# A change to a kernel

A Trainium2 kernel in raw Bass. Each change is traced through the code before it is run; then its result is given, and at the end why.

## The inputs

From the reference program:

~~~python
D_MODEL = 1024
BATCH = 1
SEQ = 256
DEPTH = 2
GRID_W = 64
CTX_LEN = 256
QBLK = 128
ROPE_THETA = 10000.0
EPS = 1e-6
NEG = -1e30
DH = 64
N_BRANCH = 4
BR_WIDTH = 8 * DH
H_A = 8
Q_LORA = 256
KV_LORA = 128
NOPE_A = 64
ROPE_A = 32
V_A = 64
H_B = 8
KV_B = 2
WINDOW = 128
H_C = 8
KH_MAX = 8
KW = 16
H_D = 8
KV_D = 2
D_FF = 256 * (-(-8 * D_MODEL // (3 * 256)))
MOD_CHUNKS = 6
IN_SPLITS = (
    ('a_cq', Q_LORA), ('a_ckv', KV_LORA), ('a_kr', ROPE_A),
    ('b_q', H_B * DH), ('b_k', KV_B * DH), ('b_v', KV_B * DH),
    ('c_q', H_C * DH), ('c_k', H_C * DH), ('c_v', H_C * DH),
    ('d_q', H_D * DH), ('d_k', KV_D * DH), ('d_v', KV_D * DH),
    ('gate', N_BRANCH * D_MODEL),
)
IN_COLS = sum(w for _, w in IN_SPLITS)
kernel_name = 'hybrid_gated_mixer_dit'
_drawn_inputs = setup_inputs
def setup_inputs(seed: int = 0) -> dict:
    key = jax.random.key(seed)
    ks = jax.random.split(key, 23)
    f32 = jnp.float32
    def nrm(k, shape, std):
        return jax.random.normal(k, shape, f32) * std
    def gain(k, n):
        return 1.0 + 0.05 * jax.random.normal(k, (DEPTH, n), f32)
    L = DEPTH
    return {
        'x': nrm(ks[0], (BATCH, SEQ, D_MODEL), 1.0),
        'c': nrm(ks[1], (BATCH, D_MODEL), 1.0),
        'ctx': nrm(ks[2], (BATCH, CTX_LEN, D_MODEL), 1.0),
        'c_ctx': nrm(ks[3], (D_MODEL,), 1.0),
        'w_mod': nrm(ks[4], (L, D_MODEL, MOD_CHUNKS * D_MODEL), 0.5 * D_MODEL ** -0.5),
        'b_mod': nrm(ks[5], (L, MOD_CHUNKS * D_MODEL), 0.02),
        'g_pre_mix': gain(ks[6], D_MODEL),
        'g_post_mix': gain(ks[7], D_MODEL),
        'g_pre_ffn': gain(ks[8], D_MODEL),
        'g_post_ffn': gain(ks[9], D_MODEL),
        'w_in': nrm(ks[10], (L, D_MODEL, IN_COLS), D_MODEL ** -0.5),
        'g_a_q': gain(ks[11], Q_LORA),
        'g_a_kv': gain(ks[12], KV_LORA),
        'w_a_uq': nrm(ks[13], (L, Q_LORA, H_A * (NOPE_A + ROPE_A)), Q_LORA ** -0.5),
        'w_a_ukv': nrm(ks[14], (L, KV_LORA, H_A * (NOPE_A + V_A)), KV_LORA ** -0.5),
        'sink_b': nrm(ks[15], (L, H_B), 0.5),
        'rpb_c': nrm(ks[16], (L, H_C, 2 * KH_MAX - 1, 2 * KW - 1), 0.2),
        'g_d_q': gain(ks[17], DH),
        'g_d_k': gain(ks[18], DH),
        'w_branch': nrm(ks[19], (L, N_BRANCH, BR_WIDTH, D_MODEL), BR_WIDTH ** -0.5),
        'w_out': nrm(ks[20], (L, D_MODEL, D_MODEL), D_MODEL ** -0.5),
        'w_ffn_in': nrm(ks[21], (L, D_MODEL, 2 * D_FF), D_MODEL ** -0.5),
        'w_ffn_out': nrm(ks[22], (L, D_FF, D_MODEL), D_FF ** -0.5),
    }
def setup_inputs(seed=0):
    import zlib
    import numpy as np
    out = dict(_drawn_inputs(seed))
    spreads = {}
    factors = {'g_pre_mix': 3.043,
     'g_post_ffn': 2.845,
     'g_a_q': 8.0,
     'g_a_kv': 4.893,
     'sink_b': 64.0,
     'rpb_c': 6.678,
     'g_d_q': 8.0,
     'g_d_k': 8.0}
    for name, (base, spread) in spreads.items():
        noise = np.random.default_rng([zlib.crc32(name.encode()), seed]).standard_normal(out[name].shape)
        drawn = base * np.exp(spread * noise) if base else spread * noise
        out[name] = jnp.asarray(drawn.astype(out[name].dtype))
    for name, factor in factors.items():
        out[name] = (out[name] * factor).astype(out[name].dtype)
    return out
~~~

## The kernel

This version passes the check below. Parts that the changes do not touch are left out, as marked.

~~~python
from contextlib import ExitStack
import numpy as np
import concourse.bass as bass
from concourse import mybir
ALU = mybir.AluOpType
ACT = mybir.ActivationFunctionType
F32 = mybir.dt.float32
F32R = mybir.dt.float32r
AX_X = mybir.AxisListType.X
P = 128
DEPTH, D, SEQ, CTX, DFF, DH = 2, 1024, 256, 256, 2816, 64
NTOK = SEQ + CTX
KT = D // P
GRID = 64
# ... lines 15 to 18 left out
DA = NOPE + ROPE
# ... lines 20 to 22 left out
for _n, _w in WIDTHS:
    OFF[_n] = sum(w for _, w in WIDTHS[:len(OFF)])
FT = DFF // P
# ... lines 26 to 33 stand in the diff
MOD0_POOL, MOD0_DVE = 2 * P, 11 * P
ROWS = 85
CONST = {}
# ... lines 37 to 40 left out
NFIRST, NKEPT, NCONST = CONST['power'][1], CONST['halves'][1], CONST['maskB'][1]
O_HI, O_LO, Q_AT, K_AT, V_AT, PT_AT = 0, 8192, 16384, 18432, 20480, 22528
ARENA = PT_AT + 4096
# ... lines 44 to 50 stand in the diff
RINGS = {'acc': 3, 'raw': 3, 'tmp': 2, 'fil': 2, 'gate': 8, 'Q': 2, 'K': 2, 'V': 2, 'S': 2, 'P': 2, 'Pn': 2, 'T': 1,
         'PT': 2, 'pv': 1, 'w': W_RING, 'load': L_RING, 'merge': 1, 'bias': 2, 'tab': 2, 'small': 2, 'mod': 2}
SIGNALS = {
# ... lines 54 to 71 left out
class ModPlan:
    def __init__(self, p):
        self.p, self.owed, self.todo, self.per = p, 0.0, [], MOD_COLS // P
        self.fresh, self.free_after, self.layer = 0, None, 0
        for l, chunks in ((0, range(MOD0 // P, 48, self.per)), (1, range(0, 48, self.per))):
            for ch in chunks:
                self.todo += [('modw', (l, ch), j) for j in range(KT // 2)] + [('modsum', (l, ch), 0)]
# ... lines 79 to 81 left out
    def rest(self, l):
        while self.todo and self.todo[0][1][0] <= l:
            self.some(1)
        self.p.mods_done.append([key for kind, key, _ in self.p.steps if kind == 'modw'][-1])
    def some(self, rate):
        p, first = self.p, True
        self.owed += rate
        while self.todo and self.todo[0][1][0] == self.layer and self.owed >= 1:
            kind, key, j = self.todo[0]
            if kind == 'modsum' and not first:
                break
            self.todo.pop(0)
            self.owed -= 1
            first = False
            l, ch = key
            sides = 2 if l == 0 or ch < 16 else 1
            if kind == 'modw':
                if self.fresh:
                    p.mod_after[key, j] = self.free_after
                    self.fresh -= 1
# ... lines 102 to 108 stand in the diff
                    p.step('coef', (0, 1 if ch < 24 else 2))
class Plan:
    def __init__(self):
        self.steps, self.tile = [], {}
        self.slot, self.freed, self.users = {}, {}, {r: [] for r in RINGS}
        self.kgen, self.last_main, self.before = {}, None, {}
        self.mod_after, self.mods_done = {}, []
        self.loads, self.lo, self.on_pool = [], {}, set()
    def step(self, kind, key, **facts):
        self.steps.append((kind, key, facts))
    def take(self, ring, key, *frees):
        users = self.users[ring]
        n = RINGS[ring]
        self.slot[ring, key] = len(users) % n
        self.freed[ring, key] = users[-n] if len(users) >= n else ()
        users.append(frees)
    def gemm(self, key, pieces, src, kt_of, rows, n, frees, need=(), ring='acc'):
        self.take(ring, key, *frees)
        self.tile[key] = dict(pieces=pieces, src=src, kt=kt_of, rows=rows, n=n, need=need, ring=ring)
        out = []
        for j, _ in enumerate(pieces):
            out.append(('mm', (key, j), {}))
        return out
def win_pieces(l, name, c0, cols=P, halves=None):
    starts = [OFF[name] + h * DH for h in halves] if halves else [OFF[name] + c0]
    return [dict(w='w_in', l=l, row=4 * j, nk=4, cols=cols, starts=starts) for j in range(2)]
def build_plan():
    p = Plan()
    S = p.steps
# ... lines 138 to 153 left out
        for kt in range(KT + 1):
# ... lines 155 to 161 left out
        for kt in range(KT + 1):
# ... lines 163 to 173 left out
    for kt in range(KT):
# ... lines 175 to 188 left out
    mods = ModPlan(p)
    mods.enter(0, ('coef', 'coef_ready', (0, 0)))
    for l in range(DEPTH):
        last = l == DEPTH - 1
        nq = SEQ if last else NTOK
# ... lines 194 to 197 left out
        def proj(name, key, n, c0=0, cols=P, halves=None, frees=(), need=None):
# ... lines 199 to 228 left out
        units = [('A', h, [h]) for h in range(8)] + [('B', j, [j, j + 4]) for j in range(4)] \
            + [('C', j, [2 * j, 2 * j + 1]) for j in range(4)] + [('D', j, [j, j + 4]) for j in range(4)]
        kgen, items, of_unit = {}, [], []
        for b, j, heads in units:
            u = (l, b, j)
            kgen[u] = (l, b, 0) if b in 'BD' else u
            mine = []
            for h in heads:
                mine += [(u, h, 'x', 0), (u, h, 'x', 1)] + ([] if last else [(u, h, 'c', 0)])
            items += mine
            of_unit.append(mine)
        last_item = {}
# ... lines 241 to 255 stand in the diff
                if kind == 'D':
                    p.take('fil', key, ('stat_sum', key))
                    p.step('evacsq', key, rows=(0, rows), n=n)
            def stat():
                p.take('acc', ('stat', key), ('stat_mean', key))
                p.step('stat', key, srcs=[key], nh=2, dim=DH, n=n)
            def gain():
# ... lines 263 to 265 left out
            def rotate():
                t = 'A' if kind == 'A' else 'B'
                p.take('acc', ('rot', key), ('rope_sin', key))
                p.step('rot', key, rows=rows, t=t, normed=kind == 'D')
                p.take('tmp', ('rope', key), ('roped', key))
                p.step('rope', key, rows=rows, t=t)
            def store():
# ... lines 273 to 284 stand in the diff
                p.take('raw', key, ('v_turned', key))
                p.step('evac', key, rows=(P - wide, P), n=NTOK)
            def turn():
                p.take('acc', ('vtr', key), ('v_lo', key))
                p.step('vtr', key, wide=wide)
            def store():
# ... lines 291 to 298 stand in the diff
            qfree = ('scores', last_item[u])
            kfree = ('scores', last_item['K', gen])
            vfree = ('pv_done', last_item['K', gen][:3])
            if b == 'A':
                key, qkey = (l, 'A', 'kv', j), (l, 'A', 'q', j)
                def kv():
                    S.extend(p.gemm(key, [dict(w='ukv', l=l, h=j)], 'ckv', lambda _: range(1), P, NTOK,
                                    [('op_lo', key), ('raw_ready', key)], {0: [('op_lo', ckv)]}))
                def kstore():
                    p.take('K', gen, kfree)
                    p.step('qks', key, src='acc', rows=(0, NOPE), n=NTOK, dst=('K', gen))
                qs = chain(qkey, 'A', nq, lambda: p.gemm(
# ... lines 311 to 317 stand in the diff
            done = 'op_lo' if b == 'C' else 'rawsq_ready' if b == 'D' else 'raw_ready'
            qkey, nkey, vkey = ((l, b, x, j) for x in 'qkv')
            qs = chain(qkey, b, nq, lambda: proj(low + '_q', qkey, nq, c0=j * P, halves=halves,
                                                 frees=[(done, qkey)]), 'Q', u, qfree, g=(l, 83))
            if gen != u and j:
                return qs
            ks = chain(nkey, b, NTOK, lambda: proj(low + '_k', nkey, NTOK, c0=own, frees=[(done, nkey)]),
                       'K', gen, kfree, g=(l, 84))
            vs = v_chain(vkey, gen, vfree, P, lambda: proj(low + '_v', vkey, NTOK, c0=own,
                                                           frees=[('raw_ready', vkey)]))
            if b == 'C':
                return ks + qs + vs
            if b == 'B':
                return ks[:3] + qs[:2] + [ks[3], qs[2]] + vs[:3] + [qs[3], ks[4], vs[3], qs[4], vs[4]]
            return ks[:3] + qs[:2] + [ks[3], qs[2], ks[4], vs[0], vs[1], ks[5], vs[2], qs[3], ks[6], qs[4], vs[3], qs[5],
                                      vs[4], qs[6]]
        def bias_steps(u, i):
            if i == 0:
                p.take('bias', u, ('scores', last_item[u]))
            p.take('tab', (u, i), ('bias_full', (u, i)))
            p.step('tab', (u, i))
            p.step('bias', (u, i), l=l)
        def emit(item_no):
            k = item_no
            if 1 <= k <= len(items):
                if items[k - 1][0][1] == 'B':
                    p.step('sinksum', items[k - 1])
                p.step('den', items[k - 1])
            if 2 <= k < len(items) + 2:
                it2 = items[k - 2]
                g = it2[:3]
                if it2[3] == 0:
                    p.take('PT', g, ('pv_done', g))
                p.take('T', it2, ('pt_lo', it2))
                p.step('tr', it2)
                p.step('trs', it2)
            if k < len(items):
                it = items[k]
                p.take('S', it, ('exp_done', it))
                p.take('P', it, ('prob_ready', it))
                p.take('Pn', it, ('p_turned', it))
                p.take('small', it, ('prob_ready', it))
                p.step('sc', it)
                p.step('mx', it)
        def emit_pv(k):
            if 2 <= k < len(items) + 2 and (items[k - 2][2] == 'c' or items[k - 2][3] == 1):
                g = items[k - 2][:3]
# ... lines 365 to 454 stand in the diff
        p.step('ms', (l, KT - 1), n=nq)
        def output(name, nmo, pieces_of, src, kts, need):
# ... lines 457 to 503 left out
        post(nmf, l, 1, nq, (l + 1, 'pre_mix') if not last else None)
    for tt in range(SEQ // P):
        for half in range(2):
            p.take('acc', ('tout', tt, half), ('out_copied', (tt, half)))
# ... lines 508 to 514 stand in the diff
        p.take('w', key, ('piece_used', key))
    order, done, first = [], 0, 0
    for st in S:
# ... lines 518 to 523 left out
    p.steps = order
    at = {(kind, key): i for i, (kind, key, _) in enumerate(order)}
    mod_keys = [key for kind, key, _ in order if kind == 'modw']
    loads = [(at['split', use[i - L_RING]] if i >= L_RING else -1, 0, 'piece', key) for i, key in enumerate(use)]
    for i, key in enumerate(mod_keys):
# ... lines 529 to 534 left out
    p.loads = [(what, key) for _, _, what, key in sorted(loads, key=lambda v: v[:2])]
    return p
def build(nc, x, c, ctx, c_ctx, w_mod, b_mod, g_pre_mix, g_post_mix, g_pre_ffn, g_post_ffn, w_in, g_a_q, g_a_kv,
          w_a_uq, w_a_ukv, sink_b, bias_rows, g_d_q, g_d_k, w_branch, w_out, w_ffn_in, w_ffn_out, consts, out):
    plan = build_plan()
    steps, tile = plan.steps, plan.tile
    weights = dict(w_in=w_in, w_mod=w_mod, w_branch=w_branch, w_out=w_out, w_ffn_in=w_ffn_in, w_ffn_out=w_ffn_out)
    count, total = {}, {}
    for kind, key, f in steps:
# ... lines 544 to 547 left out
    for what, key in plan.loads:
# ... lines 549 to 559 left out
    with ExitStack() as es:
        def sb(name, shape, dt=F32):
            return es.enter_context(nc.sbuf_tensor(name, shape, dt))
        sem = {name: es.enter_context(nc.semaphore(name)) for name in total}
        load_sem = [es.enter_context(nc.semaphore(f"load{k}")) for k in range(L_RING)]
        mod_load = [es.enter_context(nc.semaphore(f"mod_load{k}")) for k in range(RINGS['mod'])]
# ... lines 566 to 577 left out
        H = sb("H", [P, KT, NTOK])
        U = [sb(f"U{a}", [P, KT, NTOK], F32R) for a in ('hi', 'lo')]
        with ExitStack() as start:
            mod0_w = start.enter_context(nc.sbuf_tensor("mod0_w", [P, KT, MOD0], F32))
            mod0_acc = start.enter_context(nc.sbuf_tensor("mod0_acc", [P, 2, MOD0_DVE], F32))
# ... lines 583 to 593 stand in the diff
        w_ring = sb("w_ring", [P, W_RING, 2, PIECE], F32R)
# ... lines 595 to 600 stand in the diff
        mask_r = sb("mask_r", [P, 512], F32R)
        mod_ring1 = Y[:, P_AT:P_AT + RINGS['mod'] * 2 * MOD_COLS].rearrange("p (r k m) -> p r k m", k=2, m=MOD_COLS)
# ... lines 603 to 605 left out
        mod_sums1 = flat[:, 0:2 * MOD_COLS].rearrange("p (s m) -> p s m", s=2)
        par = sb("par", [P, DEPTH, ROWS])
        sc = sb("sc", [P, 2, KT])
        mod = sb("mod", [P, DEPTH, 48, 2])
# ... lines 610 to 612 left out
        stat = sb("stat", [P, 3, 8])
# ... lines 614 to 618 left out
        def acc(key):
            return bank[6] if ('merge', key) in plan.slot else bank[plan.slot['acc', key]]
        def s_bank(it):
            return bank[3 + plan.slot['S', it]]
        def t_bank(it):
# ... lines 624 to 634 stand in the diff
        def gate_tile(key):
            l, dt, _ = key
            return H[:, dt, 0:NTOK] if l == 0 else H[:, dt, SEQ:NTOK]
# ... lines 638 to 641 left out
        def prob(ring, it):
            at = (P_AT if ring == 'P' else PN_AT) + plan.slot[ring, it] * NTOK
            return Y[:, at:at + NTOK]
        def z(at, n=NTOK):
# ... lines 646 to 648 left out
        def staged(ring, gen, part):
            at = {'Q': Q_AT, 'K': K_AT, 'V': V_AT}[ring] + (2 * plan.slot[ring, gen] + part) * NTOK
# ... lines 651 to 653 left out
        def bias_r(u, i, part):
            at = BIAS_AT[plan.slot['bias', u]] + (2 * i + part) * 384
            return z(at, 384)
        def operand(src, part, kt, n):
# ... lines 658 to 664 stand in the diff
            s = w_ring[:, plan.slot['w', key], part, :]
            cols = {'uq': DA, 'ukv': P}.get(pc['w'], pc.get('cols'))
            return s[:, kt * cols:(kt + 1) * cols]
# ... lines 668 to 679 left out
        def split_places(eng, key, f):
            r0, r1 = f['rows']
            n = f['n']
            ring, gen = f['dst']
            if f['src'] == 'acc':
                eng.wait_ge(sem['piece_used'], count['piece_used', last_piece(key)])
                src = acc(key)[r0:r1, 0:n]
            else:
                ready = 'roped' if ('roped', key) in count else 'normed'
                eng.wait_ge(sem[ready], count[ready, key])
                src = raw(key)[r0:r1, 0:n]
# ... lines 691 to 702 left out
        def pt_places(it, part):
# ... lines 704 to 706 left out
            dst = pt(it[:3], part)[:, 0:2, :].rearrange("p k (t q) -> p k t q", t=2)
            return dst, t_bank(it)[:, :].rearrange("p (t k q) -> p k t q", t=2, k=2)
        def v_column(u, h):
# ... lines 710 to 716 stand in the diff
        block = es.enter_context(nc.Block())
        @block.sync
        def _(sp):
            sp.dma_start(crows[0:8, 0, :], c.rearrange("b (k p) -> (b k) p", p=P)).then_inc(s_c, 16)
            sp.dma_start(crows[8:16, 0, :], c_ctx.rearrange("(k p) -> k p", p=P)).then_inc(s_c, 16)
            sp.dma_start(C[:, 0:NFIRST], consts[:, 0:NFIRST]).then_inc(s_first, 16)
# ... lines 723 to 743 left out
            sp.dma_start(C[:, NFIRST:], consts[:, NFIRST:NKEPT]).then_inc(s_const, 16)
            sp.dma_start(wide[:, :], consts[:, NKEPT:]).then_inc(s_const, 16)
            for what, key in plan.loads:
# ... lines 747 to 750 left out
                if what == 'back':
                    sp.wait_ge(sem['gate_mul'], count['gate_mul', (0, key, 3)])
                    sp.dma_start(H[:, key, :], h_kept[:, key, :]).then_inc(s_back, 16)
                    continue
                if what == 'mod':
# ... lines 756 to 758 left out
                    if key in plan.mod_after:
                        _, name, k_ = plan.mod_after[key]
# ... lines 761 to 769 left out
                done = load_sem[plan.slot['load', key]]
                l = pc['l']
                if pc['w'] == 'uq':
                    h = pc['h']
                    sp.dma_start(dst.rearrange("p (k m) -> p k m", k=2),
                                 w_a_uq[l, :, h * DA:(h + 1) * DA].rearrange("(k p) m -> p k m", p=P)).then_inc(done, 16)
                elif pc['w'] == 'ukv':
                    h = pc['h']
                    sp.dma_start(dst, w_a_ukv[l, :, h * P:(h + 1) * P]).then_inc(done, 16)
                else:
# ... lines 780 to 782 left out
                    for i, c0 in enumerate(pc['starts']):
                        sp.dma_start(dst.rearrange("p (k m) -> p k m", k=pc['nk'])[:, :, i * m:(i + 1) * m],
                                     w[r0:r0 + pc['nk'] * P, c0:c0 + m].rearrange("(k p) m -> p k m", p=P))\
                            .then_inc(done, 16)
            for tt in range(SEQ // P):
                sp.wait_ge(sem['out_copied'], count['out_copied', (tt, 1)])
                sp.dma_start(out[0, tt * P:(tt + 1) * P, :], Y[:, tt * D:(tt + 1) * D]).then_inc(s_out, 16)
            sp.wait_ge(s_out, 16 * (SEQ // P))
        n_rows = 16 * DEPTH * 12
        @block.gpsimd
        def _(pool):
            for kind, key, f in steps:
# ... lines 795 to 828 left out
                        ins = pool.tensor_scalar(fil[:, plan.slot['fil', k2], r], tmp[:, plan.slot['tmp', k2], r],
                                                 is_ab(f['l'], 2 * f['which'])[:, kt, side:side + 1],
                                                 shift(f['l'], f['which'], kt, side), ALU.mult, ALU.add)
# ... lines 832 to 862 left out
                elif kind == 'gacc':
                    l, dt, n = key
                    pool.wait_ge(sem['gate_mul'], count['gate_mul', key])
                    if n == 1:
                        pool.wait_ge(sem['gate_mul'], count['gate_mul', (l, dt, 0)])
                    else:
                        pool.wait_ge(sem['gate_acc'], count['gate_acc', (l, dt, n - 1)])
                    a = macc((l, dt))[:, 0:f['n']]
                    pool.tensor_tensor(a, a, fil[:, plan.slot['fil', ('gate', key)], 0:f['n']],
                                       ALU.add).then_inc(sem['gate_acc'], 1)
# ... lines 873 to 876 left out
                    pool.tensor_tensor(operand('hid', 1, key[1], n), fil[:, plan.slot['fil', ('ffn', key)], 0:n],
                                       operand('hid', 0, key[1], n).bitcast(F32),
                                       ALU.subtract).then_inc(sem['hid_lo'], 1)
        @block.scalar
        def _(act):
            for kind, key, f in steps:
# ... lines 883 to 899 left out
                elif kind == 'sq':
                    nm, kt = key
                    n = f['n']
                    act.wait_ge(sem[f['made'][0]], count[f['made']])
# ... lines 904 to 906 left out
                    src = H[:, kt, 0:n] if f['what'] == 'H' else acc(('y', key))[:, 0:n]
                    act.activation(dst, src, ACT.Square).then_inc(sem['sq_done'], 1)
                elif kind == 'yev':
                    act.wait_ge(sem['piece_used'], count['piece_used', last_piece(('y', key))])
                    if key == ((0, 'post_ffn'), 0):
                        act.wait_ge(sem['mod_acc'], count['mod_acc', plan.mods_done[1]])
                    act.activation(y_tile(key[1])[:, 0:f['n']], acc(('y', key))[:, 0:f['n']],
                                   ACT.Copy).then_inc(sem['y_ready'], 1)
                elif kind == 'apA':
# ... lines 916 to 918 left out
                    act.wait_ge(sem['coef_ready'], count['coef_ready', (f['l'], 2 * f['which'])])
# ... lines 920 to 925 left out
                elif kind in ('evac', 'evacsq'):
                    r0, r1 = f['rows']
                    n = f['n']
                    act.wait_ge(sem['piece_used'], count['piece_used', last_piece(key)])
                    src = acc(key)[r0:r1, 0:n]
                    if kind == 'evac':
                        for name, k_ in plan.freed['raw', key]:
                            act.wait_ge(sem[name], count[name, k_])
                        act.activation(raw(key)[r0:r1, 0:n], src, ACT.Copy).then_inc(sem['raw_ready'], 1)
# ... lines 935 to 943 left out
                elif kind == 'vs':
# ... lines 945 to 947 left out
                    dst, src = v_places(key, f, 0)
                    act.activation(dst, src, ACT.Copy).then_inc(sem['v_hi'], 1)
# ... lines 950 to 956 left out
                elif kind == 'bias':
                    u, i = key
# ... lines 959 to 965 stand in the diff
                    sm = small[:, plan.slot['small', key]]
                    act.wait_ge(sem['negmax_ready'], count['negmax_ready', key])
                    for name, k_ in plan.freed['P', key]:
# ... lines 969 to 976 left out
                elif kind == 'trs':
                    act.wait_ge(sem['p_turned'], count['p_turned', key])
                    for name, k_ in plan.freed['PT', key[:3]]:
                        act.wait_ge(sem[name], count[name, k_])
                    dst, src = pt_places(key, 0)
# ... lines 982 to 989 stand in the diff
                    n = f['n']
                    act.wait_ge(sem['piece_used'], count['piece_used', last_piece(('gate', key))])
                    for name, k_ in plan.freed['gate', key]:
# ... lines 993 to 995 left out
                    act.activation(gate_tile(key)[:, 0:n], acc(('gate', key))[:, 0:n],
                                   ACT.Tanh, scale=0.5).then_inc(sem['gate_tanh'], 1)
                elif kind == 'ms':
                    l, dt = key
                    n = f['n']
                    act.wait_ge(sem['gate_acc'], count['gate_acc', (l, dt, 3)])
                    act.activation(operand('M', 0, dt, n), macc(key)[:, 0:n], ACT.Copy, scale=0.5)\
                        .then_inc(sem['m_hi'], 1)
                elif kind == 'fsig':
                    n = f['n']
                    act.wait_ge(sem['piece_used'], count['piece_used', last_piece(('fa', key))])
# ... lines 1007 to 1015 left out
                elif kind == 'tout':
                    tt, half = key
                    act.wait_ge(sem['out_turned'], count['out_turned', key])
                    at = tt * D + half * 512
# ... lines 1020 to 1022 left out
        def _(dve):
            for kind, key, f in steps:
# ... lines 1025 to 1061 left out
                elif kind == 'modw':
# ... lines 1063 to 1066 left out
                    for i in range(2):
                        kt = 2 * j + i
                        if kt:
                            dve.wait_ge(sem['mod_first' if i else 'mod_acc'], count['mod_acc', key] - 1 + i)
# ... lines 1071 to 1078 left out
                        ins.then_inc(sem['mod_acc' if i else 'mod_first'], 1)
# ... lines 1080 to 1092 left out
                                      ALU.add).then_inc(sem['mod_ready'], 1)
                elif kind == 'coef':
                    l, g = key
                    dve.wait_ge(sem['mod_ready'], count['mod_ready', (l, (0 if l == 0 else 14, 22, 46)[g])])
# ... lines 1097 to 1140 left out
                    dve.tensor_tensor(U[1][:, kt, 0:n], fil[:, plan.slot['fil', ('ap', nm, kt)], 0:n],
                                      U[0][:, kt, 0:n].bitcast(F32), ALU.subtract).then_inc(sem['ap_lo'], 1)
# ... lines 1143 to 1247 left out
                    dve.tensor_tensor(lo, src, hi.bitcast(F32), ALU.subtract).then_inc(sem['o_lo'], 1)
                elif kind == 'gmul':
# ... lines 1250 to 1252 left out
                    dve.wait_ge(sem['piece_used'], count['piece_used', last_piece(('up', key))])
# ... lines 1254 to 1259 left out
                    dve.scalar_tensor_tensor(out=dst, in0=gate_tile(key)[:, 0:n], scalar=1.0,
                                             in1=acc(('up', key))[:, 0:n], op0=ALU.add,
                                             op1=ALU.mult).then_inc(sem['gate_mul'], 1)
# ... lines 1263 to 1269 left out
                elif kind == 'fsig':
# ... lines 1271 to 1273 left out
                    dve.tensor_tensor(t, t, acc(('fa', key))[:, 0:n], ALU.mult).then_inc(sem['ffn_silu'], 1)
                elif kind == 'fh':
                    n = f['n']
                    dve.wait_ge(sem['ffn_silu'], count['ffn_silu', key])
                    dve.wait_ge(sem['piece_used'], count['piece_used', last_piece(('fb', key))])
                    for name, k_ in plan.freed['fil', ('ffn', key)]:
                        dve.wait_ge(sem[name], count[name, k_])
                    dve.tensor_tensor(fil[:, plan.slot['fil', ('ffn', key)], 0:n],
                                      tmp[:, plan.slot['tmp', ('ffn', key)], 0:n], acc(('fb', key))[:, 0:n],
                                      ALU.mult).then_inc(sem['ffn_h'], 1)
        @block.tensor
        def _(pe):
# ... lines 1286 to 1290 left out
            for kind, key, f in steps:
# ... lines 1292 to 1299 left out
                elif kind == 'xin':
# ... lines 1301 to 1304 left out
                    for tt in range(NTOK // P):
                        at = tt * D + key * P
                        ins = pe.transpose(acc(('xin', key))[:, tt * P:(tt + 1) * P], Y[:, at:at + P], ident)
                    ins.then_inc(sem['xin_turned'], 1)
                elif kind == 'mm':
# ... lines 1310 to 1317 left out
                    kts = list(g['kt'](j))
                    lastp = j == len(g['pieces']) - 1
                    pe.wait_ge(sem['w_hi'], count['w_hi', key])
                    pe.wait_ge(sem[plan.lo[key]], count[plan.lo[key], key])
# ... lines 1322 to 1325 left out
                    ins.then_inc(sem['piece_used'], 1)
# ... lines 1327 to 1335 left out
                elif kind == 'mod0sum':
                    pe.wait_ge(sem['mod0_pool'], KT)
                    pe.wait_ge(sem['mod0_dve'], KT)
                    for c0 in range(MOD0_DVE // P):
                        for side in range(2):
                            ins = pe.matmul(mod0_bank[:, 2 * c0 + side:2 * c0 + side + 1],
                                            mod0_acc[:, side, c0 * P:(c0 + 1) * P], const('ones'), start=True,
# ... lines 1343 to 1349 stand in the diff
                        for side in range(f['sides']):
                            ins = pe.matmul(mod_bank(key)[:, 2 * c0 + side:2 * c0 + side + 1],
                                            mod_sum(key[0], side)[:, c0 * P:(c0 + 1) * P], const('ones'), start=True,
# ... lines 1353 to 1388 left out
                elif kind == 'rot':
# ... lines 1390 to 1392 left out
                    ready = 'normed' if f['normed'] else 'raw_ready'
                    pe.wait_ge(sem[ready], count[ready, key])
# ... lines 1395 to 1405 left out
                elif kind == 'sc':
# ... lines 1407 to 1410 left out
                    pe.wait_ge(sem['op_lo'], count['op_lo', (l, 'A', 'kv', j) if b == 'A' else (l, b, 'k', gen[2])])
# ... lines 1412 to 1523 left out
def kernel(**inputs):
# ... lines 1525 to 1528 left out
    for name in _INS:
# ... lines 1530 to 1532 left out
        args.append(nc.dram_tensor(f"in_{name}", a.shape, mybir.dt.from_np(a.dtype), kind="ExternalInput").ap())
    arrays["in_consts"] = constant_table()
    args.append(nc.dram_tensor("in_consts", (P, NCONST), F32, kind="ExternalInput").ap())
# ... lines 1536 to 1539 left out
~~~

## The check

Each version is built for the chip and then run in the instruction-level simulator with its race detector on. The run must end, and the outputs must be finite and agree with the reference within bounds. A version can fail by a data race, a semaphore race, a deadlock, NaN or inf, wrong values, a read of memory that it has not written, or a refusal by the build. The simulator fills memory that was never written with NaN and refuses most reads of bytes that still belong to an earlier tile.

## Change 1, to the kernel above

~~~diff
--- before.py
+++ after.py
@@ -26,8 +26,9 @@
 PIECE = 512
 W_RING = 5
 L_RING = 4
-EX_AT = (1, 3, 3, 3)
-MOD_RATE = (1.45, 2.0)
+EX_AFTER = 1000
+PV_AFTER = 5000
+MOD_RATE = 0.92
 AHEAD = 4
 MOD_COLS = 256
 MOD0 = 16 * P
@@ -44,7 +45,8 @@
 M_HI, M_LO = Q_AT, Q_AT + KT * NTOK
 H_HI, H_LO = 0, FT * NTOK
 CQ_HI, CQ_LO, CKV_HI, CKV_LO = O_HI + 6144, O_HI + 7168, O_LO + 6144, O_LO + 6656
-BIAS_AT = (O_HI, O_LO)
+BIAS_AT = (O_HI + 4096, O_LO + 4096)
+BIAS = 4 * 384
 QUARTER = 4 * NTOK
 RAW_AT, P_AT, PN_AT, BT_AT = 0, 1536, 2560, 3584
 FARENA = 4096
@@ -102,7 +104,7 @@
                 p.take('mod', (key, j), ('mod_acc', (key, j)))
                 p.step('modw', (key, j), sides=sides)
             else:
-                p.take('acc' if l else 'pv', ('mod', key), ('mod_ready', key))
+                p.take('acc', ('mod', key), ('mod_ready', key))
                 p.step('modsum', key, sides=sides)
                 p.step('modadd', key, first=ch, chunks=self.per, sides=sides)
                 if l == 0 and ch + self.per in (24, 48):
@@ -241,15 +243,17 @@
         for it in items:
             last_item[it[0]] = it
             last_item['K', kgen[it[0]]] = it
-        def pieces_then(make):
+        def piece_cost(n, kts=4):
+            return 3 * kts * n
+        TURN = 4 * 256
+        def pieces_then(make, cost, count=2):
             steps = []
             def first():
                 steps.extend(make())
                 S.append(steps.pop(0))
-            return first, lambda: S.append(steps.pop(0))
+            return [(cost, first)] + [(cost, lambda: S.append(steps.pop(0)))] * (count - 1)
         def chain(key, kind, n, make, ring, gen, free, rows=P, g=None):
-            first, rest = pieces_then(make)
-            out = [first] if kind == 'A' else [first, rest]
+            out = pieces_then(make, piece_cost(n, 2), 1) if kind == 'A' else pieces_then(make, piece_cost(n))
             def evac():
                 p.take('raw', key, ('op_hi', key), ('op_lo', key))
                 p.step('evac', key, rows=(0, rows), n=n)
@@ -273,12 +277,12 @@
                 p.take(ring, gen, free)
                 p.step('qks', key, src='acc' if kind == 'C' else 'raw', rows=(0, rows), n=n, dst=(ring, gen))
             if kind != 'C':
-                out.append(evac)
+                out.append((0, evac))
             if kind == 'D':
-                out += [stat, gain]
+                out += [(2 * n, stat), (4 * n, gain)]
             if kind != 'C':
-                out.append(rotate)
-            return out + [store]
+                out.append((TURN, rotate))
+            return out + [(0, store)]
         def v_chain(key, gen, free, wide, make=None):
             out = []
             def evac():
@@ -291,8 +295,8 @@
                 p.take('V', gen, free)
                 p.step('vs', key, wide=wide, dst=gen)
             if make:
-                out += list(pieces_then(make))
-            return out + [evac, turn, store]
+                out += pieces_then(make, piece_cost(NTOK))
+            return out + [(0, evac), (TURN, turn), (0, store)]
         def projection(u):
             _, b, j = u
             gen = kgen[u]
@@ -311,7 +315,7 @@
                     qkey, [dict(w='uq', l=l, h=j)], 'cq', lambda _: range(2), DA, nq, [('raw_ready', qkey)],
                     {0: [('op_lo', cq[1]), ('op_lo', cq[0])]}), 'Q', u, qfree, rows=DA)
                 vs = v_chain(key, gen, vfree, DH)
-                return [qs[0], kv, qs[1], vs[0], kstore, qs[2], vs[1], qs[3], vs[2]]
+                return [qs[0], (piece_cost(NTOK, 1), kv), qs[1], vs[0], (0, kstore), qs[2], vs[1], qs[3], vs[2]]
             low = b.lower()
             halves = [j, j + 4] if b in 'BD' else None
             own = j * P if b == 'C' else 0
@@ -365,90 +369,140 @@
                 p.take('pv', g, ('o_lo', g))
                 p.step('pv', g)
                 p.step('ov', g)
-        class Merge:
-            def __init__(self):
-                self.todo = [(0, dt * per // 8, f) for dt in range(KT) for f in self.gate(dt, 0)]
-                for n in range(1, 4):
-                    for dt in range(KT):
-                        self.todo += [(n, n * per + 2, f) for f in self.up(dt, n - 1, 'merge') + self.gate(dt, n)]
-            def gate(self, dt, n):
-                k = (l, dt, n)
-                def gate():
-                    S.extend(p.gemm(('gate', k), [dict(w='w_in', l=l, row=4 * j, nk=4, cols=P,
+        per = len(items) // 4
+        def gate(dt, n):
+            k = (l, dt, n)
+            steps = []
+            def first():
+                steps.extend(p.gemm(('gate', k), [dict(w='w_in', l=l, row=4 * j, nk=4, cols=P,
                                                        starts=[OFF['gate'] + n * D + dt * P]) for j in range(2)],
                                     'U', lambda j: range(4 * j, 4 * j + 4), P, nq, [('gate_tanh', k)], ring='merge'))
-                def sig():
-                    p.take('gate', k, ('gate_mul', k))
-                    p.step('gsig', k, n=nq)
-                return [gate, sig]
-            def up(self, dt, n, ring):
-                k = (l, dt, n)
-                end = items[(n + 1) * per - 1][:3]
-                def up():
-                    S.extend(p.gemm(('up', k), [dict(w='w_branch', l=l, b=n, row=0, nk=4, cols=P, starts=[dt * P])],
-                                    'O', lambda _: range(4 * n, 4 * n + 4), P, nq, [('gate_mul', k)],
-                                    {0: [('o_lo', end)]}, ring=ring))
-                def mul():
-                    if n:
-                        p.take('fil', ('gate', k), ('gate_acc', k))
-                    p.step('gmul', k, n=nq)
-                    if n:
-                        p.step('gacc', k, n=nq)
-                return [up, mul]
-            def left(self, n):
-                return self.todo and self.todo[0][0] < n
-            def advance(self):
-                self.todo.pop(0)[2]()
-        per = len(items) // 4
-        merge = Merge()
-        def merge_some(*which):
-            if not merge.todo or merge.todo[0][2].__name__ not in which or slot < merge.todo[0][1]:
-                return
-            merge.advance()
+                S.append(steps.pop(0))
+            def sig():
+                p.take('gate', k, ('gate_mul', k))
+                p.step('gsig', k, n=nq)
+            return [(piece_cost(nq), first), (piece_cost(nq), lambda: S.append(steps.pop(0))), (0, sig)]
+        def up(dt, n):
+            k = (l, dt, n)
+            end = items[(n + 1) * per - 1][:3]
+            def first():
+                S.extend(p.gemm(('up', k), [dict(w='w_branch', l=l, b=n, row=0, nk=4, cols=P, starts=[dt * P])],
+                                'O', lambda _: range(4 * n, 4 * n + 4), P, nq, [('gate_mul', k)],
+                                {0: [('o_lo', end)]}))
+            def mul():
+                if n:
+                    p.take('fil', ('gate', k), ('gate_acc', k))
+                p.step('gmul', k, n=nq)
+                if n:
+                    p.step('gacc', k, n=nq)
+            return [(piece_cost(nq), first), (0, mul)]
+        class Filler:
+            def __init__(self):
+                self.todo, self.late = [], []
+            def flush(self):
+                while self.late:
+                    self.late.pop(0)()
+            def piece(self):
+                cost, make = self.todo.pop(0)
+                make()
+                self.flush()
+                while self.todo and not self.todo[0][0]:
+                    self.late.append(self.todo.pop(0)[1])
+                return cost
+        fill = Filler()
+        def base_cost(k):
+            c = 0
+            if k < len(items):
+                c += 3 * NTOK if items[k][2] == 'x' else 6 * CTX
+            if 2 <= k < len(items) + 2:
+                c += TURN
+                if items[k - 2][2] == 'c' or items[k - 2][3] == 1:
+                    c += 12 * SEQ if items[k - 2][2] == 'x' else 6 * SEQ
+            return c
+        def spread_over(micro, slots):
+            whole, gone, out = sum(c for c, _ in micro), 0, [[] for _ in range(slots)]
+            for c, make in micro:
+                at = min(slots - 1, int((gone + c / 2) * slots / whole))
+                out[at].append((c, make))
+                gone += c
+            return out
+        def levels(forced, work):
+            lo, hi = 0, sum(forced) + work
+            for _ in range(60):
+                mid = (lo + hi) / 2
+                lo, hi = (mid, hi) if sum(max(0, mid - f) for f in forced) < work else (lo, mid)
+            return [max(0, lo - f) for f in forced]
+        def run_slot(k, micro, owed):
+            emit(k)
+            spent, ex, pv, turn = 0, k >= len(items), False, 0
+            if l == 0:
+                mods.some(MOD_RATE)
+            micro = list(micro)
+            while micro or (fill.todo and owed >= fill.todo[0][0] / 2):
+                more = fill.todo and owed >= fill.todo[0][0] / 2
+                if micro and (not micro[0][0] or not more or turn == 0):
+                    cost, make = micro.pop(0)
+                    make()
+                    if cost:
+                        fill.flush()
+                        turn = 1
+                else:
+                    cost, turn = fill.piece(), 0
+                    owed -= cost
+                spent += cost
+                if not ex and spent >= EX_AFTER:
+                    p.step('ex', items[k])
+                    ex = True
+                if ex and not pv and spent >= PV_AFTER:
+                    emit_pv(k)
+                    pv = True
+            if not ex:
+                p.step('ex', items[k])
+            if not pv:
+                emit_pv(k)
+            fill.flush()
+            return owed
         p.kgen.update(kgen)
-        for micro in projection((l, 'A', 0)):
+        fill.todo = gate(0, 0) + gate(1, 0)
+        for cost, micro in projection((l, 'A', 0)):
+            if cost == TURN:
+                fill.piece()
             micro()
+        while fill.todo:
+            fill.piece()
+        fill.flush()
+        n_slots = len(items) + 3
+        micros, bias_at = [[] for _ in range(n_slots)], {}
         at_item = 0
         for un, mine in enumerate(of_unit):
-            micro = []
             if un + 1 < len(units):
                 u2 = (l, *units[un + 1][:2])
-                micro = projection(u2)
-            keep = micro.pop() if micro and len(micro) > 7 or micro and units[un + 1][0] == 'A' else None
-            put = 0
-            for i in range(len(mine)):
-                slot = at_item + i
-                ex_at = EX_AT[slot // per]
-                if l == 0 and slot == 2 * per:
-                    mods.rest(0)
-                emit(slot)
-                merge_some('sig', 'mul')
-                if l == 0 and slot < 2 * per:
-                    mods.some(MOD_RATE[slot // per])
-                upto = -(-len(micro) * (i + 1) // len(mine))
-                if len(mine) - i <= 2 and un + 1 < len(units) and units[un + 1][0] == 'C':
-                    while merge.left(2):
-                        merge.advance()
-                    bias_steps(u2, i - len(mine) + 2)
-                for m_no, m in enumerate(micro[put:upto]):
-                    if m_no == ex_at:
-                        p.step('ex', mine[i])
-                    m()
-                if upto - put <= ex_at:
-                    p.step('ex', mine[i])
-                put = upto
-                emit_pv(at_item + i)
-                merge_some('gate', 'up')
-                if keep and i == len(mine) - 1:
-                    keep()
+                micros[at_item:at_item + len(mine)] = spread_over(projection(u2), len(mine))
+                if units[un + 1][0] == 'C':
+                    for i in range(2):
+                        bias_at[at_item + len(mine) - 2 + i] = (u2, i)
             at_item += len(mine)
-        for i in range(2):
-            emit(at_item + i)
-            emit_pv(at_item + i)
-        while merge.left(4):
-            merge.advance()
+        forced = [base_cost(k) + sum(c for c, _ in micros[k]) for k in range(n_slots)]
+        for n in range(4):
+            a, b = n * per + 3 if n else 0, (n + 1) * per + 3
+            if n == 0:
+                fill.todo += [step for dt in range(2, KT) for step in gate(dt, 0)]
+            else:
+                fill.todo += up(0, n - 1) + up(1, n - 1)
+                for dt in range(KT):
+                    fill.todo += gate(dt, n) + (up(dt + 2, n - 1) if dt + 2 < KT else [])
+            quota, owed = levels(forced[a:b], sum(c for c, _ in fill.todo)), 0
+            for k in range(a, b):
+                if k in bias_at:
+                    bias_steps(*bias_at[k])
+                owed = run_slot(k, micros[k], owed + quota[k - a])
+            while fill.todo:
+                fill.piece()
+            fill.flush()
+        if l == 0:
+            mods.rest(0)
         for dt in range(KT):
-            for stage in merge.up(dt, 3, 'acc'):
+            for _, stage in up(dt, 3):
                 stage()
             if dt:
                 p.step('ms', (l, dt - 1), n=nq)
@@ -508,7 +562,7 @@
             p.step('tout', (tt, half))
     use = [key for kind, key, _ in S if kind == 'mm']
     for key in use:
-        if key[0][0] not in ('gate', 'up', 'y', 'fa', 'fb'):
+        if key[0][0] not in ('gate', 'up', 'y', 'fa', 'fb') or key[0][0] == 'gate' and key[0][1][0] == 0:
             p.on_pool.add(key)
         p.lo[key] = 'w_lo_pool' if key in p.on_pool else 'w_lo_dve'
         p.take('load', key, (p.lo[key], key))
@@ -583,11 +637,9 @@
             mod0_product = start.enter_context(nc.sbuf_tensor("mod0_product", [P, 2, MOD0_POOL], F32))
         with ExitStack() as over:
             parts = [over.enter_context(nc.sbuf_tensor(name, shape, F32)) for name, shape in (
-                ('under0', [P, 2 * QUARTER]), ('mod_place0', [P, RINGS['mod'], 2, MOD_COLS]),
-                ('under1', [P, QUARTER - RINGS['mod'] * 2 * MOD_COLS]), ('merge_sum0', [P, 4, NTOK]),
-                ('under2', [P, 2 * QUARTER]), ('mod_place1', [P, 2, MOD_COLS]), ('under3', [P, QUARTER - 2 * MOD_COLS]),
-                ('merge_sum1', [P, 4, NTOK]))]
-        merge_sum, mod_places = (parts[3], parts[7]), (parts[1], parts[5])
+                ('under0', [P, 2 * QUARTER + BIAS]), ('mod_place0', [P, 2, MOD_COLS]), ('merge_sum0', [P, 4, NTOK]),
+                ('under1', [P, 2 * QUARTER + BIAS]), ('mod_place1', [P, 2, MOD_COLS]), ('merge_sum1', [P, 4, NTOK]))]
+        merge_sum, mod_places = (parts[2], parts[5]), (parts[1], parts[4])
         Z = sb("Z", [P, ARENA], F32R)
         Y = sb("Y", [P, FARENA])
         load_ring = sb("load_ring", [P, L_RING, PIECE])
@@ -595,6 +647,7 @@
         tmp = sb("tmp", [P, 2, NTOK])
         fil = sb("fil", [P, 2, NTOK])
         wide = sb("wide", [P, NTOK])
+        mod_sums0 = sb("mod_sums0", [P, 2, MOD_COLS])
         tab = sb("tab", [P, 2, 384])
         C = sb("C", [P, NKEPT])
         ident_r = sb("ident_r", [P, P], F32R)
@@ -624,11 +677,11 @@
             return bank[5]
         pv_bank, mod0_bank = bank[7], bank[4]
         def mod_w(key):
-            return (mod_ring1 if key[0][0] else mod_places[0])[:, plan.slot['mod', key]]
+            return mod_ring1[:, plan.slot['mod', key]] if key[0][0] else mod_places[plan.slot['mod', key]][:, :, :]
         def mod_sum(l, side):
-            return (mod_sums1 if l else mod_places[1])[:, side, :]
+            return (mod_sums1 if l else mod_sums0)[:, side, :]
         def mod_bank(key):
-            return acc(('mod', key)) if key[0] else pv_bank
+            return acc(('mod', key))
         def raw(key):
             at = RAW_AT + plan.slot['raw', key] * NTOK
             return Y[:, at:at + NTOK]
@@ -658,7 +711,7 @@
             if src == 'U':
                 return U[part][:, kt, 0:n]
             at = {'cq': (CQ_HI, CQ_LO), 'ckv': (CKV_HI, CKV_LO), 'O': (O_HI, O_LO), 'M': (M_HI, M_LO),
-                  'hid': (H_HI, H_LO)}[src][part] + (kt % 12 if src == 'O' else kt) * NTOK
+                  'hid': (H_HI, H_LO)}[src][part] + (kt % 8 if src == 'O' else kt) * NTOK
             return z(at, n)
         def w_slice(key, part, kt):
             pc = tile[key[0]]['pieces'][key[1]]
@@ -710,7 +763,7 @@
             return {'A': 0, 'B': h // 4 * DH, 'C': h % 2 * DH, 'D': h // 4 * DH}[u[1]]
         def o_places(g):
             u, h, side = g
-            i = 'ABCD'.index(u[1]) % 3 * 4 + h // 2
+            i = 'ABCD'.index(u[1]) % 2 * 4 + h // 2
             r0 = h % 2 * DH
             t0 = 0 if side == 'x' else SEQ
             return (o_tile(0, i)[r0:r0 + DH, t0:t0 + SEQ], pv_bank[0:DH, 0:SEQ], o_tile(1, i)[r0:r0 + DH, t0:t0 + SEQ])
@@ -959,7 +1012,6 @@
                     act.wait_ge(sem['bias_full'], count['bias_full', key])
                     for name, k_ in plan.freed['bias', u]:
                         act.wait_ge(sem[name], count[name, k_])
-                    act.wait_ge(sem['piece_used'], count['piece_used', (('up', (u[0], KT - 1, 0)), 0)])
                     act.activation(bias_r(u, i, 0), Y[:, BT_AT:BT_AT + 384], ACT.Copy).then_inc(sem['bias_hi'], 1)
                 elif kind == 'ex':
                     u, h = key[0], key[1]
@@ -982,8 +1034,9 @@
                     act.activation(dst, src, ACT.Copy).then_inc(sem['pt_hi'], 1)
                 elif kind == 'ov':
                     act.wait_ge(sem['pv_done'], count['pv_done', key])
-                    if key[0] == (0, 'C', 0):
-                        act.wait_ge(sem['mod_acc'], count['mod_acc', plan.mods_done[0]])
+                    if key[0][1:] in (('C', 0), ('D', 0)):
+                        done = ('up', (key[0][0], KT - 1, 'CD'.index(key[0][1])))
+                        act.wait_ge(sem['piece_used'], count['piece_used', (done, 0)])
                     dst, src, _ = o_places(key)
                     act.activation(dst, src, ACT.Copy).then_inc(sem['o_hi'], 1)
                 elif kind == 'gsig':
@@ -1343,7 +1396,7 @@
                                             stop=True, skip_group_check=True)
                     ins.then_inc(sem['mod0_sum'], 1)
                 elif kind == 'modsum':
-                    for name, k_ in plan.freed['acc' if key[0] else 'pv', ('mod', key)]:
+                    for name, k_ in plan.freed['acc', ('mod', key)]:
                         pe.wait_ge(sem[name], count[name, k_])
                     pe.wait_ge(sem['mod_acc'], count['mod_acc', (key, KT // 2 - 1)])
                     for c0 in range(MOD_COLS // P):
~~~

### Trace

1. Hunks in order.
- Constants: `EX_AFTER`, `PV_AFTER`, `MOD_RATE = 0.92`; `BIAS_AT` moves to Z words 4096 and 12288.
- `ModPlan`: layer-0 `modsum` takes ring `acc` (3 banks) instead of `pv`.
- Chains become (cost, step) pairs.
- Merge: the `Merge` class gives way to `Filler`, `levels` and `run_slot`; every `up` now takes `acc`; gates keep `merge` (bank 6).
- Layer-0 gate low parts go to the Pool engine.
- Z overlays are resized; new buffer `mod_sums0`.
- O tiles: `kt % 8`, index `% 2 * 4`.
- ACT: the wait in `bias` is removed; the wait in `ov` is replaced.
- PE: `modsum` waits on the `acc` ring.

2. Overlays. `under0` is 2*2048 + 1536 = 5632 words, `mod_place0` 512 up to 6144, `merge_sum0` 2048 up to 8192. O uses 8*512 = 4096 words, bias fills 4096..5632 (`(2*i+part)*384`, four parts). All disjoint, and the second half starts at 8192 = O_LO.

3. Are the removed waits still needed? The `bias` wait protected O tiles 0..2, which bias no longer covers. The old `ov` wait protected mod_places under the C tiles; they now lie past bias. Both go with their overlap.

4. O reuse: C overwrites A's tiles, D overwrites B's. `ov` for ('C',0) waits on `piece_used` of up(7,0). For layer 0, per = 24; C0's first complete group is item 49, so its `ov` falls at slot 51. Phase 1 covers slots 27..50 and drains its fill, so up(7,0) is earlier. D: slot 75, phase 2 ends at 74. The low write follows the high one. Closed by `act.wait_ge(sem['piece_used'], count['piece_used', (done, 0)])`.

5. Space: `mod_sums0` adds 2 KiB per partition. NKEPT and several tensors are left out, so no total can be formed.

6. Merge ring: gate dt+1's first mm can be emitted before gate dt's `gsig`, since `piece` runs `make()` and then `flush()`. PE waits there on a step later in the plan. Only that mm (and a weight split) stands between, and `gsig` needs just earlier pieces, so ACT arrives. No cycle here.

7. Ring `acc` has three banks, and a take waits on `users[-n]`, the third taker before it. Question: can three takes fall between a projection's first mm and its evacuation? A B unit's projection takes its bank in `first`, and its bank is freed by `raw_ready` in `evac`.

8. Spread for unit B1, projected in B0's six slots 24..29. With j = 1, `if gen != u and j: return qs`. Costs: 3*4*512 = 6144 twice, evac 0, rotate 1024, store 0; whole 13312.
- first: 3072*6/13312 = 1.38, slot 25.
- second: 9216*6/13312 = 4.15, slot 28.
- evac: 12288*6/13312 = 5.54, slot 29.

So the bank is held from slot 25 to slot 29.

9. Modulation steps: layer 0 has chunks of four `modw` and one `modsum`; at 0.92 per slot, at most one step per call. Step 25, the fifth modsum, needs call 28 (25/0.92 = 27.2), which is slot 27. This counts from zero owed; whether left-out lines advance `mods` earlier is not shown. Any modsum in slots 26..28 has the same effect.

10. Fill quota in phase 1. Work: 8 ups (49152) plus 16 gate pieces (98304) = 147456. Base cost repeats 5632, 4096, 2560 from slot 27. Adding micros, forced is 5632 at 27, 4096+6144 = 10240 at 28, and 188416 over slots 27..50. The level is (188416+147456)/24 = 13994.7.
- Slot 27: quota 8363; up(0,0) is emitted (6144), 2219 left, below 3072.
- Slot 28: 2219+3755 = 5974; the micro goes first (`turn == 0`), then up(1,0) is emitted.

11. The `acc` takes in order are: q of B1 (slot 25), modsum (27), up(0,0) (27), up(1,0) (28). Slots 25..28 hold no other projection step: B0's ended in slot 23, and gates use `merge`. At up(1,0)'s take `users[-3]` is B1's q, so `freed` is its `raw_ready`. Its PE wait line (1310 to 1317) is left out, but `freed` is what that ring exists for.

12. Does ACT reach that evac while PE stands at up(1,0)? Slot 29 opens with `emit(29)`: k-2 = 27 gives `p.step('tr', it2)` and `p.step('trs', it2)`. Evac follows later in the slot. ACT's `trs` does `act.wait_ge(sem['p_turned'], count['p_turned', key])`, and that transpose lies behind up(1,0) on PE. The Trainium skill states that ScalarE's queue is strict FIFO and that PE reorders only weight loads, so neither engine passes its wait. PE waits for ACT's evac, ACT waits for PE's transpose: a cycle.

13. Middle trip, B2: first in slot 31, evac 35. By the same count, takes between are modsum (32) and up(3,0) (33); slot 33 also adds a gate piece and slot 34 nothing. Two takes only, so B2 is clean. Layer 1's B1 has first in 16, second in 18, evac in 19, and its ups start at slot 19 with no modsum, so the window is shut. The fault sits at the phase 0/1 border of layer 0, where two ups come back to back.

14. Last trip: `up(dt, 3)` after the slots emits gemm and mul together, so each bank is freed at once. The gate ring runs dt 0..7 for every n, matching `gate_tile`, with up(dt, n-1) always ahead of gate(dt, n).

15. Weighing: the data layout and O reuse hold. The cycle of steps 7 to 12 rests on static order, so it holds on every timing; what could move it is an unseen early advance of `mods` or the unseen wait line. A space refusal would come first but nothing printed supports it. The run is expected to hang in layer 0 with PE at up(1,0).

Verdict before the run: it deadlocks (chance of passing: 13 in 100).

### Result

The version deadlocked.

~~~text
DeadlockException: Deadlock detected!
simulate(): machine quiescent with 7 timeline(s) still parked — deadlock:
  Core 0: PE waits for ACT, ACT waits for PE.
  Core 0: PE is stuck at I-16415 (EventSemaphore, just before kernel.py:1341): raw_ready (Sem128) is 23 and must be >= 24. ACT I-4359 (Activation, kernel.py:987) would add 1, but comes 3 instructions after I-4354, where ACT is stuck; 48 more instructions would add to it.
  Core 0: ACT is stuck at I-4354 (EventSemaphore, just before kernel.py:1034): p_turned (Sem150) is 27 and must be >= 28. PE I-16434 (Matmult, kernel.py:1499) would add 1, but comes 18 instructions after I-16415, where PE is stuck; 132 more instructions would add to it.
  Core 0: DVE is stuck at I-9188 (TensorScalarPtr, kernel.py:1313): piece_used (Sem127) is 49 and must be >= 50. PE I-16428 (Matmult, kernel.py:1343) would add 1, but comes 13 instructions after I-16415, where PE is stuck; 590 more instructions would add to it.
  Core 0: SP is stuck at I-269 (DMACopy, kernel.py:815): mod_acc (Sem149) is 21 and must be >= 22. DVE I-9207 (TensorScalarPtr, kernel.py:1130) would add 1, but comes 12 instructions after I-9188, where DVE is stuck; 138 more instructions would add to it.
  Core 0: PL is stuck at I-2147 (EventSemaphore, just before kernel.py:903): rec_ready (Sem146) is 28 and must be >= 29. DVE I-9193 (Reciprocal, kernel.py:1292) would add 1, but comes 3 instructions after I-9188, where DVE is stuck; 131 more instructions would add to it.
~~~

## Trying a fix

Steps 7 to 12 found it. PE lacks `raw_ready` 24, ACT's evac at line 987; ACT lacks `p_turned` 28, PE's transpose behind that wait. DVE, SP and PL queue behind. Interleaved `up` tiles must leave `acc`; moving only `modsum` would leave two back-to-back ups there.

~~~diff
--- before.py
+++ after.py
@@ -383,5 +383,5 @@
                 p.step('gsig', k, n=nq)
             return [(piece_cost(nq), first), (piece_cost(nq), lambda: S.append(steps.pop(0))), (0, sig)]
-        def up(dt, n):
+        def up(dt, n, ring='merge'):
             k = (l, dt, n)
             end = items[(n + 1) * per - 1][:3]
@@ -389,5 +389,5 @@
                 S.extend(p.gemm(('up', k), [dict(w='w_branch', l=l, b=n, row=0, nk=4, cols=P, starts=[dt * P])],
                                 'O', lambda _: range(4 * n, 4 * n + 4), P, nq, [('gate_mul', k)],
-                                {0: [('o_lo', end)]}))
+                                {0: [('o_lo', end)]}, ring=ring))
             def mul():
                 if n:
@@ -503,5 +503,5 @@
             mods.rest(0)
         for dt in range(KT):
-            for _, stage in up(dt, 3):
+            for _, stage in up(dt, 3, 'acc'):
                 stage()
             if dt:
~~~

Interleaved ups use bank 6, so an open projection now meets at most a modsum and one other projection's take before its evacuation. A merge take may precede its release in the plan by one mm, but that release needs only earlier work. The last ups stay on `acc`, where each `gmul` follows at once. The remaining risks are a second fault hidden by the early hang, in the `fil` ring around the D statistics, and left-out waits on reused memory. Chance of passing: 77 in 100.

The patched version passed the check.

The run confirms that the hang is gone in the simulator; the patched version was not run on a chip. It cures the order, giving up one part of the change: interleaved `up` tiles share the one `merge` bank with the gates again. "must leave `acc`" is too strong for the hang shown: with `modsum` alone moved, B1's query, up(0,0) and up(1,0) fit three banks. Holding only up(1,0) until B1's evacuation would clear that place, but by the same count B3 then meets the same cycle at up(6,0). Neither was run.

## Why change 1 failed

The rule comes from the code: an `acc` bank is reused only after the signals that `take` recorded for its third-last user, so the step that raises them must not need, directly or through its own engine's queue, work that is queued behind the new user's wait. Before change 1, layer-0 modsums took `pv` and phase ups took `merge`. On `acc`, a modsum, up(0,0) and up(1,0) all came between B1's take and its evacuation, and on ACT that evacuation stood behind a `trs` that needed a transpose queued after up(1,0) on PE.

A chip would hang too: ScalarE's queue is strict FIFO and TensorE pulls only weight loads ahead, as the Trainium skill's TensorE page states.

The trace in hindsight. The forecast was right. Steps 8 to 12 decided it and hold: slots 25, 27, 28 and 29 and the level 13994.7 recount, and item 27 is the 28th transpose, matching `p_turned`.

Step 9 assumed zero owed at slot 0. The message's `mod_acc` of 21 supports it: 29 calls at 0.92 give 26 steps, which are 21 `modw` and 5 modsums.

Step 11 rested on a left-out PE wait; the message shows PE waiting on `raw_ready`. Step 5's open space total did not stop the build. The failing run never reached the later units and layer 1 of steps 13 and 14. The patched version ran them and passed, but with the interleaved ups on `merge`, so it does not test step 13's counts of takes on `acc`. Step 13 is false where it places the fault only at the phase 0/1 border: it counts B2 and not B3. With the same costs, B3's query is taken in slot 37 and evacuated in slot 41. The seventh modsum (step 35, call 39 from zero owed) and up(5,0) fall in slot 38, and up(6,0) falls in slot 40. Those are again three takes before the evacuation, with two ups that are not back to back, and slot 41 opens with a `trs` that needs a transpose behind up(6,0). The failing run stopped before it, and the patch removes it too, because up(5,0) and up(6,0) leave `acc`.

To carry over. When a change moves work onto a shared bank ring in a static multi-engine order, count the takes between each user's take and the step that frees it, and check whether that freeing step, or anything ahead of it in its engine's queue, waits for work that the stalled engine has queued later. Count every user, since one clean trip says nothing of the next.
